# A change to a kernel

A Trainium2 kernel in Tile. Each change is traced through the code before it is run; then its result is given, and at the end why.

## The inputs

From the reference program:

~~~python
D_MODEL = 1024
BATCH = 1
SEQ = 512
DEPTH = 2
BLOCK = 128
HEAD_DIM = 64
N_HEADS_FOX = 16
N_HEADS_DIL = 16
WIDTH_FOX = N_HEADS_FOX * HEAD_DIM
WIDTH_DIL = N_HEADS_DIL * HEAD_DIM
DIL_PATTERNS = ((128, 1), (512, 4), (2048, 16))
N_HEADS_RET = 4
RET_QK_DIM = 256
RET_V_DIM = 512
RET_CHUNK = 128
ROT_BASE = 10000.0
EPS = 1e-6
NEG = -1e30
N_EVEN = (DEPTH + 1) // 2
N_ODD = DEPTH // 2
EVEN_IN = 4 * WIDTH_FOX + N_HEADS_FOX + 4 * WIDTH_DIL
EVEN_MIX = WIDTH_FOX + WIDTH_DIL
ODD_IN = 2 * N_HEADS_RET * RET_QK_DIM + 2 * N_HEADS_RET * RET_V_DIM
ODD_MIX = N_HEADS_RET * RET_V_DIM
kernel_name = "hybrid_fox_dilated_retention_trunk"
f32 = jnp.float32
_drawn_inputs = setup_inputs
def setup_inputs(seed: int = 0) -> dict:
    key = jax.random.key(seed)
    ks = jax.random.split(key, 12)
    x = jax.random.normal(ks[0], (BATCH, SEQ, D_MODEL), f32)
    even_norm = 1.0 + 0.02 * jax.random.normal(ks[1], (N_EVEN, D_MODEL), f32)
    even_w_in = jax.random.normal(ks[2], (N_EVEN, D_MODEL, EVEN_IN), f32) * D_MODEL ** -0.5
    even_b_f = jax.random.uniform(ks[3], (N_EVEN, N_HEADS_FOX), f32, 1.0, 5.0)
    even_w_out = jax.random.normal(ks[4], (N_EVEN, EVEN_MIX, D_MODEL), f32) * EVEN_MIX ** -0.5
    odd_norm = 1.0 + 0.02 * jax.random.normal(ks[5], (N_ODD, D_MODEL), f32)
    odd_w_in = jax.random.normal(ks[6], (N_ODD, D_MODEL, ODD_IN), f32) * D_MODEL ** -0.5
    odd_w_out = jax.random.normal(ks[7], (N_ODD, ODD_MIX, D_MODEL), f32) * ODD_MIX ** -0.5
    final_norm = 1.0 + 0.02 * jax.random.normal(ks[8], (D_MODEL,), f32)
    return {"x": x, "even_norm": even_norm, "even_w_in": even_w_in, "even_b_f": even_b_f,
            "even_w_out": even_w_out, "odd_norm": odd_norm, "odd_w_in": odd_w_in,
            "odd_w_out": odd_w_out, "final_norm": final_norm}
def setup_inputs(seed=0):
    import zlib
    import numpy as np
    out = dict(_drawn_inputs(seed))
    spreads = {}
    factors = {'even_norm': 6.559,
     'final_norm': 8.992,
     'odd_norm': 8.0,
     'odd_w_in': 2.768,
     'odd_w_out': 2.772}
    for name, (base, spread) in spreads.items():
        noise = np.random.default_rng([zlib.crc32(name.encode()), seed]).standard_normal(out[name].shape)
        drawn = base * np.exp(spread * noise) if base else spread * noise
        out[name] = __import__('jax').numpy.asarray(drawn.astype(out[name].dtype))
    for name, factor in factors.items():
        out[name] = (out[name] * factor).astype(out[name].dtype)
    return out
~~~

## The kernel

This version passes the check below. Lines that stand in the diff are not repeated here, as marked.

~~~python
from contextlib import ExitStack
import numpy as np
import concourse.bass as bass
from concourse import mybir
from concourse._compat import with_exitstack
F32 = mybir.dt.float32
F32R = mybir.dt.float32r
AF = mybir.ActivationFunctionType
ALU = mybir.AluOpType
PSUM = bass.MemoryType.PSUM
P = 128
S = 512
D = 1024
KT = D // P
NT = S // P
EPS = 1e-6
MASKED = 1e30
OFF = (0, 128, 384, 768)
OFFT = (0, 512, 896, 1152)
TRI = 1280
def _tables():
    p = np.arange(P)[:, None]
    g = np.arange(S)[None, :]
    ident = np.eye(P, dtype=np.float32)
    d = p - g + 384
    mult = ((d >= 0) & (d <= 128)).astype(np.int64)
    mult += (d >= 0) & (d % 4 == 0)
    mult += (d >= 0) & (d % 16 == 0)
    dil = np.where(mult > 0, -np.log(np.maximum(mult, 1).astype(np.float64)), MASKED).astype(np.float32)
    causal = np.where(np.arange(P)[None, :] <= p, 0.0, MASKED).astype(np.float32)
    half = 128
    inv = (np.float32(1.0) / (np.float32(10000.0) ** np.linspace(0.0, 1.0, half, dtype=np.float32))).astype(np.float32)
    ang = (np.arange(S, dtype=np.float32)[None, :] * inv[:, None]).astype(np.float32)
    rot = np.stack([np.cos(ang.astype(np.float64)), np.sin(ang.astype(np.float64))], axis=1).astype(np.float32)
    lg = np.log1p(-np.power(np.float32(2.0), np.float32(-5.0) - np.arange(4, dtype=np.float32))).astype(np.float32)
    rel = (g - p).astype(np.float64)
    dec = np.where(rel[:, None, :] >= 0,
                   np.exp(lg.astype(np.float64)[None, :, None] * np.maximum(rel, 0.0)[:, None, :]),
                   0.0) / 16.0
    return {"ident": ident, "dil": dil, "causal": causal, "rot": rot, "dec": dec.astype(np.float32)}
@with_exitstack
def trunk(ctx: ExitStack, tc, x, even_norm, even_w_in, even_b_f, even_w_out,
          odd_norm, odd_w_in, odd_w_out, final_norm, ident_d, dil_d, causal_d, rot_d, dec_d, out):
    nc = tc.nc
    pe, act, dve, pool = nc.tensor, nc.scalar, nc.vector, nc.gpsimd
    dma = nc.sync.dma_start
    keep = ctx.enter_context(tc.tile_pool(name="keep", bufs=1))
    wp = ctx.enter_context(tc.tile_pool(name="wp", bufs=3))
    sm = ctx.enter_context(tc.tile_pool(name="sm", bufs=4))
    pp = ctx.enter_context(tc.tile_pool(name="pp", bufs=3, space=PSUM))
    ps_s = ctx.enter_context(tc.tile_pool(name="ps_s", bufs=2, space=PSUM))
    ps_t = ctx.enter_context(tc.tile_pool(name="ps_t", bufs=2, space=PSUM))
    ps_o = ctx.enter_context(tc.tile_pool(name="ps_o", bufs=1, space=PSUM))
    def r32(ap):
        return ap.bitcast(F32)
    xres = keep.tile([P, NT, D], F32, name="xres")
    xT = keep.tile([P, 2, KT, S], F32R, name="xT")
    xsrc = x[0].rearrange("(t p) d -> p t d", p=P)
    for t in range(NT):
# ... lines 60 to 79 stand in the diff
            dve.tensor_tensor(lo, src, r32(hi), ALU.subtract)
# ... lines 81 to 87 stand in the diff
            for k in range(4):
                kt = 4 * q + k
# ... lines 90 to 148 stand in the diff
    with ExitStack() as l0:
        cst = l0.enter_context(tc.tile_pool(name="cst0", bufs=1))
        qp = l0.enter_context(tc.tile_pool(name="qp", bufs=5))
        gp = l0.enter_context(tc.tile_pool(name="gp", bufs=2))
        ap_ = l0.enter_context(tc.tile_pool(name="ap", bufs=4))
        dil = cst.tile([P, S], F32, name="dil")
        dma(out=dil, in_=dil_d)
        causal = cst.tile([P, P], F32, name="causal")
        dma(out=causal, in_=causal_d)
        bf = cst.tile([16, 1], F32, name="bf")
        dma(out=bf, in_=even_b_f.rearrange("o h -> h o"))
        c_th = cst.tile([P, NT, 16], F32, name="c_th")
# ... lines 161 to 167 stand in the diff
            l = cst.tile([P, KT, 16], F32R, name="fwl")
            split(h, l, raw)
# ... lines 170 to 176 stand in the diff
                pe.transpose(zt[:, t, :], z[:, t * P:(t + 1) * P], ident[0:16, 0:16])
            def tl(n):
                return cst.tile([P, NT * 16], F32, tag=n, name=n)
            zz = tl("f_z")
            dve.tensor_copy(zz, zt.rearrange("p t h -> p (t h)"))
            nz = tl("f_nz")
            dve.tensor_scalar(nz, zz, -1.0, None, ALU.mult)
            na = tl("f_na")
            dve.tensor_tensor(na, zz, nz, ALU.min)
            e = tl("f_e")
            act.activation(e, na, AF.Exp)
            den = tl("f_den")
            dve.tensor_scalar(den, e, 2.0, None, ALU.add)
            rec = tl("f_rec")
            dve.reciprocal(rec, den)
            s = tl("f_s")
            dve.tensor_tensor(s, e, rec, ALU.mult)
            s2 = tl("f_s2")
            dve.tensor_tensor(s2, s, s, ALU.mult)
            pol = tl("f_pol")
            dve.tensor_scalar(pol, s2, 1.0 / 21.0, None, ALU.mult)
            for n in (19, 17, 15, 13, 11, 9, 7, 5, 3):
                dve.scalar_tensor_tensor(pol, pol, 1.0 / n, s2, ALU.add, ALU.mult)
            dve.scalar_tensor_tensor(pol, pol, 1.0, s, ALU.add, ALU.mult)
            mz = tl("f_mz")
            dve.tensor_scalar(mz, zz, 0.0, None, ALU.min)
            lf = tl("f_lf")
            dve.scalar_tensor_tensor(lf, pol, -2.0, mz, ALU.mult, ALU.add)
# ... lines 205 to 213 stand in the diff
            for t in range(NT):
# ... lines 215 to 223 stand in the diff
                dma(out=r32(qb[64:128, :, :]), in_=r32(qa[64:128, :, :]))
                dma(out=r32(qb[0:64, 0, :]), in_=r32(qa[64:128, 1, :]))
# ... lines 226 to 333 stand in the diff
        ap1 = l1.enter_context(tc.tile_pool(name="ap1", bufs=2))
        rot = cst.tile([P, 2, S], F32, name="rot")
        dma(out=rot, in_=rot_d)
# ... lines 337 to 411 stand in the diff
    import numpy as _np
    import concourse.bacc as _bacc
    import concourse.tile as _tile
    from concourse import mybir as _mybir
    from concourse.bass_utils import run_bass_kernel_spmd as _run
    nc = _bacc.Bacc("TRN2", target_bir_lowering=False, num_devices=1)
    arrays, args = {}, []
    named = [(name, _np.ascontiguousarray(inputs[name])) for name in _INS] + list(_tables().items())
    for name, a in named:
        arrays[f"in_{name}_dram"] = a
        args.append(nc.dram_tensor(f"in_{name}_dram", a.shape, _mybir.dt.from_np(a.dtype), kind="ExternalInput").ap())
    for i, (shape, dtype) in enumerate(_OUTS):
        dt = _mybir.dt.from_np(_np.dtype(dtype))
        args.append(nc.dram_tensor(f"out_{i}_dram", shape, dt, kind="ExternalOutput").ap())
    with _tile.TileContext(nc) as tc:
        trunk(tc, *args)
    r = _run(nc, [arrays], core_ids=[0])
    got = tuple(r.results[0][f"out_{i}_dram"] for i in range(len(_OUTS)))
    return got[0]
~~~

## The check

Each version is built for the chip and then run in the instruction-level simulator with its race detector on. The run must end, and the outputs must be finite and agree with the reference within bounds. A version can fail by a data race, a semaphore race, a deadlock, NaN or inf, wrong values, a read of memory that it has not written, or a refusal by the build. The simulator fills memory that was never written with NaN and refuses most reads of bytes that still belong to an earlier tile. Tile gives a tile its slot at its first write; tiles of one tag take their slots in the order in which the code first writes them, while other ready work may be reordered; a deadlock over slots is found when the kernel is built. The race detector takes semaphore waits and drains, with what follows from them, as order. Queue order serves between TensorE's matmuls and transposes, except in the row-tile case below; on another engine it does not order a compute instruction's write after an earlier compute instruction's read, whatever the distance. It also counts as data races, when nothing orders them, two engines on one PSUM bank and 32-partition quadrant, reads included; two matmuls from different row tiles of one tiling mode into one bank and quadrant; and two Pool instructions in which different Q7 cores both read or both write the same 16 partitions, the cores being counted from each operand's start partition. A wait on an engine's compute instruction covers its earlier compute instructions. Most reads of SBUF or PSUM bytes last written under another tensor's name are refused, padding included.

## Change 1, to the kernel above

~~~diff
--- before.py
+++ after.py
@@ -60,20 +60,26 @@
         dma(out=xres[:, t, :], in_=xsrc[:, t, :])
     ident = keep.tile([P, P], F32, name="ident")
     dma(out=ident, in_=ident_d)
-    eps = keep.tile([P, 1], F32, name="eps")
-    pool.memset(eps, EPS)
     def norm_gain(g_row):
         g = keep.tile([P, D], F32, tag="gain", name="gain")
         dma(out=g, in_=g_row.partition_broadcast(P))
         return g
+    def rstd_of(v):
+        sd = sm.tile([P, 1], F32, tag="sd", name="sd")
+        act.activation(sd, v, AF.Sqrt)
+        r = sm.tile([P, 1], F32, tag="rs", name="rs")
+        dve.reciprocal(r, sd)
+        e = sm.tile([P, 1], F32, tag="re", name="re")
+        dve.scalar_tensor_tensor(e, r, v, r, ALU.mult, ALU.mult)
+        dve.tensor_scalar(e, e, -0.5, 1.5, ALU.mult, ALU.add)
+        dve.tensor_tensor(r, r, e, ALU.mult)
+        return r
     def rms(t, gain, dst):
         ss = sm.tile([P, 1], F32, tag="ss", name="ss")
         act.activation(dst, xres[:, t, :], AF.Square, accum_out=ss)
-        sd = sm.tile([P, 1], F32, tag="sd", name="sd")
-        act.activation(sd, ss, AF.Sqrt, bias=eps, scale=1.0 / D)
-        rs = sm.tile([P, 1], F32, tag="rs", name="rs")
-        dve.reciprocal(rs, sd)
-        dve.scalar_tensor_tensor(dst, xres[:, t, :], rs, gain, ALU.mult, ALU.mult)
+        v = sm.tile([P, 1], F32, tag="var", name="var")
+        dve.tensor_scalar(v, ss, 1.0 / D, EPS, ALU.mult, ALU.add)
+        dve.scalar_tensor_tensor(dst, xres[:, t, :], rstd_of(v), gain, ALU.mult, ALU.mult)
     def split(hi, lo, src, scale=1.0):
         act.activation(hi, src, AF.Copy, scale=scale)
         if scale == 1.0:
@@ -81,7 +87,7 @@
         else:
             dve.scalar_tensor_tensor(lo, src, scale, r32(hi), ALU.mult, ALU.subtract)
     def norm_transpose(t, gain):
-        xn = sm.tile([P, D], F32, tag="xn", name="xn", bufs=2)
+        xn = wp.tile([P, D], F32, tag="raw", name="xn")
         rms(t, gain, xn)
         for q in range(2):
             ps = ps_t.tile([P, 4, P], F32, tag="t", name="ps_xt")
@@ -90,59 +96,126 @@
                 pe.transpose(ps[:, k, :], xn[:, kt * P:(kt + 1) * P], ident)
             dst = xT[:, :, 4 * q:4 * q + 4, t * P:(t + 1) * P]
             split(dst[:, 0], dst[:, 1], ps)
-    def weights(src, deinterleave=False):
-        kt, n = src.shape[0] // P, src.shape[1]
-        raw = wp.tile([P, kt, n], F32, tag="raw", name="w_raw")
-        dma(out=raw, in_=src.rearrange("(k p) c -> p k c", p=P))
-        h = wp.tile([P, kt, n], F32R, tag="wh", name="w_h")
-        l = wp.tile([P, kt, n], F32R, tag="wl", name="w_l")
-        if deinterleave:
-            r = raw.rearrange("p k (f two) -> p k two f", two=2)
-            h4 = h.rearrange("p k (two f) -> p k two f", two=2)
-            l4 = l.rearrange("p k (two f) -> p k two f", two=2)
-            for e in range(2):
-                split(h4[:, :, e], l4[:, :, e], r[:, :, e])
-        else:
-            split(h, l, raw)
-        return h, l
+    plan, loaded, ready, late = [], [], [], {}
+    def load_next():
+        if plan:
+            src, de = plan.pop(0)
+            raw = wp.tile([P, src.shape[0] // P, src.shape[1]], F32, tag="raw", name="w_raw")
+            dma(out=raw, in_=src.rearrange("(k p) c -> p k c", p=P))
+            loaded.append((raw, de))
+    def split_next():
+        if loaded:
+            raw, de = loaded.pop(0)
+            shape = list(raw.shape)
+            wpool = late["wpool"] if de is None else wp
+            h = wpool.tile(shape, F32R, tag="wh", name="w_h")
+            l = wpool.tile(shape, F32R, tag="wl", name="w_l")
+            if de:
+                r = raw.rearrange("p k (f two) -> p k two f", two=2)
+                h4 = h.rearrange("p k (two f) -> p k two f", two=2)
+                l4 = l.rearrange("p k (two f) -> p k two f", two=2)
+                for e in range(2):
+                    split(h4[:, :, e], l4[:, :, e], r[:, :, e])
+            else:
+                split(h, l, raw)
+            ready.append((h, l))
+        load_next()
+    def weights():
+        split_next()
+        return ready.pop(0)
+    MM = 0.216
     def three(ps, ah, al, bh, bl, first, last):
         pe.matmul(ps, lhsT=ah, rhs=bh, start=first, stop=False)
         pe.matmul(ps, lhsT=ah, rhs=bl, start=False, stop=False)
         pe.matmul(ps, lhsT=al, rhs=bh, start=False, stop=last)
-    def proj_features(w, c0, deinterleave=False):
-        ps = [pp.tile([P, S], F32, tag="p", name=f"pf{b}") for b in range(2)]
-        for kc in range(2):
-            h, l = weights(w[kc * 512:(kc + 1) * 512, c0:c0 + 256], deinterleave)
-            for b in range(2):
-                for k in range(4):
-                    kt = kc * 4 + k
-                    cs = slice(b * P, (b + 1) * P)
-                    three(ps[b], h[:, k, cs], l[:, k, cs], xT[:, 0, kt, :], xT[:, 1, kt, :],
-                          kt == 0, kt == KT - 1)
-        return ps
-    def proj_tokens(w, c0):
-        ps = [pp.tile([P, 2, 256], F32, tag="p", name=f"pt{b}") for b in range(2)]
-        for kc in range(2):
-            h, l = weights(w[kc * 512:(kc + 1) * 512, c0:c0 + 256])
-            for t in range(NT):
-                for k in range(4):
-                    kt = kc * 4 + k
-                    ts_ = slice(t * P, (t + 1) * P)
-                    three(ps[t // 2][:, t % 2, :], xT[:, 0, kt, ts_], xT[:, 1, kt, ts_], h[:, k, :], l[:, k, :],
-                          kt == 0 and t % 2 == 0, kt == KT - 1 and t % 2 == 1)
-        return ps
-    def out_proj(yh, yl, w, r0, nk):
-        for cq in range(2):
-            ws = [weights(w[r0 + 256 * i:r0 + 256 * (i + 1), cq * 512:(cq + 1) * 512]) for i in range(nk // 2)]
-            for t in range(NT):
-                ps = pp.tile([P, 512], F32, tag="p", name="po")
-                for k in range(nk):
-                    h, l = ws[k // 2]
-                    ts_ = slice(t * P, (t + 1) * P)
-                    three(ps, yh[:, k, ts_], yl[:, k, ts_], h[:, k % 2, :], l[:, k % 2, :], k == 0, k == nk - 1)
-                xr = xres[:, t, cq * 512:(cq + 1) * 512]
-                dve.tensor_tensor(xr, ps, xr, ALU.add)
-    win = even_w_in[0]
+    def proj_features(w, c0, done, deinterleave=False):
+        chunks = [(w[kc * 512:(kc + 1) * 512, c0:c0 + 256], deinterleave) for kc in range(2)]
+        def work():
+            ps = [pp.tile([P, S], F32, tag="p", name=f"pf{b}") for b in range(2)]
+            for kc in range(2):
+                h, l = weights()
+                for b in range(2):
+                    for k in range(4):
+                        kt = kc * 4 + k
+                        cs = slice(b * P, (b + 1) * P)
+                        three(ps[b], h[:, k, cs], l[:, k, cs], xT[:, 0, kt, :], xT[:, 1, kt, :],
+                              kt == 0, kt == KT - 1)
+                        if kt == KT - 1:
+                            done(b, ps[b])
+                        yield 3 * MM
+        return chunks, work(), 48 * MM
+    def proj_tokens(w, c0, done):
+        chunks = [(w[kc * 512:(kc + 1) * 512, c0:c0 + 256], False) for kc in range(2)]
+        def work():
+            ps = [pp.tile([P, 2, 256], F32, tag="p", name=f"pt{b}") for b in range(2)]
+            for kc in range(2):
+                h, l = weights()
+                for t in range(NT):
+                    for k in range(4):
+                        kt = kc * 4 + k
+                        ts_ = slice(t * P, (t + 1) * P)
+                        three(ps[t // 2][:, t % 2, :], xT[:, 0, kt, ts_], xT[:, 1, kt, ts_], h[:, k, :], l[:, k, :],
+                              kt == 0 and t % 2 == 0, kt == KT - 1 and t % 2 == 1)
+                        if kt == KT - 1 and t % 2 == 1:
+                            done(t // 2, ps[t // 2])
+                        yield 1.5 * MM
+        return chunks, work(), 48 * MM
+    def out_proj(y, w, r0, nk, by_tile=None):
+        nc_ = nk // 2
+        chunks = [(w[r0 + 256 * i:r0 + 256 * (i + 1), cq * 512:(cq + 1) * 512], None if by_tile and nc_ * cq + i > 2 else False)
+                  for cq in range(2) for i in range(nc_)]
+        def one(t, cq, ws):
+            yh, yl = y()
+            ps = pp.tile([P, 512], F32, tag="p", name="po")
+            for k in range(nk):
+                h, l = ws[k // 2]
+                ts_ = slice(t * P, (t + 1) * P)
+                three(ps, yh[:, k, ts_], yl[:, k, ts_], h[:, k % 2, :], l[:, k % 2, :], k == 0, k == nk - 1)
+                if k == nk - 1:
+                    xr = xres[:, t, cq * 512:(cq + 1) * 512]
+                    dve.tensor_tensor(xr, ps, xr, ALU.add)
+                yield 3 * MM
+        def work():
+            if by_tile is None:
+                for cq in range(2):
+                    ws = [weights() for _ in range(nc_)]
+                    for t in range(NT):
+                        yield from one(t, cq, ws)
+            else:
+                ws = [[weights() for _ in range(nc_)] for cq in range(2)]
+                for t in range(NT):
+                    for cq in range(2):
+                        yield from one(t, cq, ws[cq])
+                    by_tile(t)
+        return chunks, work(), 24 * nk * MM
+    def interleave(steps, fillers):
+        total = sum(f[2] for f in fillers)
+        spent, n = 0.0, len(steps)
+        flow = (c for f in fillers for c in f[1])
+        for i, step in enumerate(steps):
+            step()
+            while spent < total * (i + 1) / n - 0.3:
+                c = next(flow, None)
+                if c is None:
+                    break
+                spent += c
+        for _ in flow:
+            pass
+    win, win1 = even_w_in[0], odd_w_in[0]
+    R = []
+    for hd in range(4):
+        r = dict(hd=hd)
+        qk = [proj_features(win1, c0 + 256 * hd, lambda b, ps, r=r, n=n: late["rotate"](r, n)(b, ps), True)
+              for n, c0 in (("k", 1024), ("q", 0))]
+        v, g = ([proj_tokens(win1, c0 + 512 * hd + 256 * c, lambda b, ps, r=r, n=n, c=c: late[n](r, c)(b, ps))
+                 for c in range(2)] for n, c0 in (("v", 2048), ("g", 4096)))
+        r["proj"] = v + g + qk if hd == 0 else qk + g + v
+        r["out"] = out_proj(lambda r=r: r["y"], odd_w_out[0], 512 * hd, 4,
+                            by_tile=(lambda t: late["final"](t)) if hd == 3 else None)
+        R.append(r)
+    fillers1 = R[0]["proj"] + [f for n in range(4) for f in (([R[n - 1]["out"]] if n else [])
+                                                             + (R[n + 1]["proj"] if n < 3 else []))] + [R[3]["out"]]
+    plan1 = [c for f in fillers1 for c in f[0]]
     gain0 = norm_gain(even_norm[0])
     for t in range(NT):
         norm_transpose(t, gain0)
@@ -161,7 +234,7 @@
         c_dram = l0.enter_context(tc.tile_pool(name="cdram", bufs=1, space=bass.MemoryType.DRAM)).tile(
             [16, S], F32, name="c_dram")
         def forget_gates():
-            c_hs = ap_.tile([16, S], F32, tag="bias", name="c_hs", bufs=1)
+            c_hs = ap_.tile([16, S], F32, tag="bias", name="c_hs", bufs=3)
             raw = cst.tile([P, KT, 16], F32, name="fw")
             dma(out=raw, in_=win[:, 4096:4112].rearrange("(k p) c -> p k c", p=P))
             h = cst.tile([P, KT, 16], F32R, name="fwh")
@@ -170,7 +243,7 @@
             pf = pp.tile([P, S], F32, tag="p", name="pfa")
             for kt in range(KT):
                 three(pf[0:16, :], h[:, kt, :], l[:, kt, :], xT[:, 0, kt, :], xT[:, 1, kt, :], kt == 0, kt == KT - 1)
-            z = ap_.tile([16, S], F32, tag="y", name="fz", bufs=1)
+            z = ap_.tile([16, S], F32, tag="cs", name="fz", bufs=2)
             act.activation(z, pf[0:16, :], AF.Identity, bias=bf, scale=1.0)
             zt = ps_t.tile([P, NT, 16], F32, tag="t", name="ps_zt")
             for t in range(NT):
@@ -205,9 +278,9 @@
             lt = ps_t.tile([16, S], F32, tag="t", name="ps_lt")
             for t in range(NT):
                 pe.transpose(lt[:, t * P:(t + 1) * P], lf[:, t * 16:(t + 1) * 16], ident)
-            lfs = ap_.tile([16, S], F32, tag="tmp", name="lfs", bufs=1)
+            lfs = ap_.tile([16, S], F32, tag="bias", name="lfs", bufs=3)
             dve.tensor_copy(lfs, lt)
-            zero = ap_.tile([16, S], F32, tag="cs", name="zero16", bufs=1)
+            zero = ap_.tile([16, S], F32, tag="cs", name="zero16", bufs=2)
             pool.memset(zero, 0.0)
             dve.tensor_tensor_scan(c_hs, lfs, zero, 0.0, ALU.add, ALU.add)
             ct = ps_t.tile([P, NT, 16], F32, tag="t", name="ps_ct")
@@ -215,9 +288,19 @@
                 pe.transpose(ct[:, t, :], c_hs[:, t * P:(t + 1) * P], ident[0:16, 0:16])
             dve.tensor_scalar(c_th, ct, -1.0, None, ALU.mult)
             dma(out=c_dram, in_=c_hs)
-        def qk_heads(ps, is_q):
-            res = []
-            if is_q:
+        def evac_k(store):
+            def done(b, ps):
+                ka = qp.tile([P, S], F32R, tag="k", name="ka", bufs=6)
+                kb = qp.tile([P, S], F32R, tag="k", name="kb", bufs=6)
+                kl = qp.tile([P, S], F32R, tag="kl", name="kl", bufs=1)
+                split(ka, kl, ps)
+                dma(out=r32(kb[64:128, :]), in_=r32(kl[64:128, :]))
+                dma(out=r32(kb[0:64, :]), in_=r32(ka[64:128, :]))
+                dma(out=r32(ka[64:128, :]), in_=r32(kl[0:64, :]))
+                store.extend([ka, kb])
+            return done
+        def evac_q(store):
+            def done(b, ps):
                 qa = qp.tile([P, 2, S], F32R, tag="q", name="qa")
                 qb = qp.tile([P, 2, S], F32R, tag="q", name="qb")
                 split(qa[:, 0, :], qa[:, 1, :], ps, scale=-0.125)
@@ -226,108 +309,157 @@
                 dma(out=r32(qb[0:64, 1, :]), in_=r32(qa[64:128, 0, :]))
                 dma(out=r32(qa[64:128, 0, :]), in_=r32(qa[0:64, 1, :]))
                 dma(out=r32(qa[64:128, 1, :]), in_=r32(qa[0:64, 0, :]))
-                return qa, qb
-            ka = qp.tile([P, S], F32R, tag="k", name="ka")
-            kb = qp.tile([P, S], F32R, tag="k", name="kb")
-            kl = qp.tile([P, S], F32R, tag="kl", name="kl", bufs=1)
-            split(ka, kl, ps)
-            dma(out=r32(kb[64:128, :]), in_=r32(ka[64:128, :]))
-            dma(out=r32(kb[0:64, :]), in_=r32(kl[64:128, :]))
-            dma(out=r32(ka[64:128, :]), in_=r32(kl[0:64, :]))
-            return ka, kb
-        def group_proj(base):
-            g = {}
-            v = gp.tile([P, NT, 4, P], F32R, tag="v", name="v")
-            for b, ps in enumerate(proj_tokens(win, base["v"])):
+                store.extend([qa, qb])
+            return done
+        def evac_v(store):
+            def done(b, ps):
+                if b == 0:
+                    store.append(gp.tile([P, NT, 4, P], F32R, tag="v", name="v"))
                 src = ps.rearrange("p t (h d) -> p t h d", d=64)
-                vv = v[:, 2 * b:2 * b + 2]
-                for hd in range(4):
-                    hi = slice(0, 64) if hd % 2 == 0 else slice(64, 128)
-                    lo = slice(64, 128) if hd % 2 == 0 else slice(0, 64)
-                    split(vv[:, :, hd, hi], vv[:, :, hd, lo], src[:, :, hd, :])
-            g["v"] = v
-            g["k"] = [t for ps in proj_features(win, base["k"]) for t in qk_heads(ps, False)]
-            g["q"] = [t for ps in proj_features(win, base["q"]) for t in qk_heads(ps, True)]
-            gate = gp.tile([P, 2, S], F32, tag="gate", name="gate")
-            for b, ps in enumerate(proj_features(win, base["g"])):
-                dve.tensor_copy(gate[:, b, :], ps)
-            act.activation(gate, gate, AF.Silu)
-            g["g"] = gate
-            return g
-        def head_attention(q, k, v, hd, bias):
-            st = sm.tile([P, 3, NT], F32, tag="st", name="st")
-            pr = []
-            for i in range(NT):
+                vv = store[0][:, 2 * b:2 * b + 2]
+                split(vv[:, :, 0::2, 0:64], vv[:, :, 0::2, 64:128], src[:, :, 0::2, :])
+                split(vv[:, :, 1::2, 64:128], vv[:, :, 1::2, 0:64], src[:, :, 1::2, :])
+            return done
+        def evac_gate(store):
+            def done(b, ps):
+                if b == 0:
+                    store.append(gp.tile([P, 2, S], F32, tag="gate", name="gate"))
+                dve.tensor_copy(store[0][:, b, :], ps)
+                if b == 1:
+                    act.activation(store[0], store[0], AF.Silu)
+            return done
+        def softmax_block(hs, i):
+            n = P * (i + 1)
+            q, k = hs["q"], hs["k"]
+            ps = ps_s.tile([P, S], F32, tag="s", name="ps_s")
+            qs = slice(i * P, (i + 1) * P)
+            pe.matmul(ps[:, 0:n], lhsT=q[:, 0, qs], rhs=k[:, 0:n], start=True, stop=False)
+            pe.matmul(ps[:, 0:n], lhsT=q[:, 1, qs], rhs=k[:, 0:n], start=False, stop=True)
+            st = sm.tile([P, 3], F32, tag="st", name="st", bufs=8)
+            pi = ap_.tile([P, n], F32, tag=f"p{i}", name="pi", bufs=2)
+            dve.tensor_tensor_reduce(pi[:, 0:n], ps[:, 0:n], hs["bias"](i), 1.0, 3e38, ALU.add, ALU.min,
+                                     st[:, 0:1])
+            act.activation(pi[:, 0:n], pi[:, 0:n], AF.Exp, bias=st[:, 0:1], scale=-1.0, accum_out=st[:, 1:2])
+            dve.reciprocal(st[:, 2:3], st[:, 1:2])
+            pool.tensor_scalar(pi[:, 0:n], pi[:, 0:n], st[:, 2:3], 1.0, ALU.mult, ALU.mult)
+            hs["p"][i] = pi
+        def transpose_block(hs, j):
+            n = S - P * j
+            pt = ps_t.tile([P, S], F32, tag="t", name="ps_pt")
+            for i in range(j, NT):
+                pe.transpose(pt[:, (i - j) * P:(i - j + 1) * P], hs["p"][i][:, j * P:(j + 1) * P], ident)
+            th = ap_.tile([P, S], F32R, tag="pth", name="pth", bufs=3)
+            tl = ap_.tile([P, S], F32R, tag="ptl", name="ptl", bufs=3)
+            split(th[:, 0:n], tl[:, 0:n], pt[:, 0:n])
+            hs["pt"][j] = th, tl
+        def pv_block(hs, j):
+            n = S - P * j
+            if j == 0:
+                hs["o"] = ps_o.tile([P, S], F32, tag="o", name="ps_o")
+            po, v = hs["o"], hs["v"][:, j, hs["hd"], :]
+            th, tl = hs["pt"][j]
+            pe.matmul(po[:, j * P:S], lhsT=v, rhs=th[:, 0:n], start=(j == 0), stop=False)
+            pe.matmul(po[:, j * P:S], lhsT=v, rhs=tl[:, 0:n], start=False, stop=(j == NT - 1))
+        def finish_head(hs):
+            g, (pair, e), po = hs["g"], divmod(hs["hd"], 2), hs["o"]
+            if e == 0:
+                g["y"] = ap_.tile([P, S], F32, tag="y", name="y", bufs=1)
+                g["tmp"] = ap_.tile([P, S], F32, tag="tmp", name="tmp", bufs=1)
+                if pair == 0:
+                    g["yh"] = gp.tile([P, 2, S], F32R, tag="yh", name="yh")
+                    g["yl"] = gp.tile([P, 2, S], F32R, tag="yl", name="yl")
+            y, tmp = g["y"], g["tmp"]
+            stay, move = (slice(0, 64), slice(64, 128)) if e == 0 else (slice(64, 128), slice(0, 64))
+            act.activation(tmp[stay, :], po[move, :], AF.Copy)
+            dve.tensor_tensor(y[stay, :], po[stay, :], tmp[stay, :], ALU.add)
+            if e == 1:
+                pool.tensor_tensor(y, y, g["gate"][0][:, pair, :], ALU.mult)
+                split(g["yh"][:, pair, :], g["yl"][:, pair, :], y)
+        def fox_bias(head):
+            made = {}
+            def make(i):
+                if "cs" not in made:
+                    made["cs"] = ap_.tile([P, S], F32, tag="cs", name="cs", bufs=2)
+                    dma(out=made["cs"], in_=c_dram[head, :].partition_broadcast(P))
                 n = P * (i + 1)
-                ps = ps_s.tile([P, S], F32, tag="s", name="ps_s")
-                qs = slice(i * P, (i + 1) * P)
-                pe.matmul(ps[:, 0:n], lhsT=q[:, 0, qs], rhs=k[:, 0:n], start=True, stop=False)
-                pe.matmul(ps[:, 0:n], lhsT=q[:, 1, qs], rhs=k[:, 0:n], start=False, stop=True)
-                pi = ap_.tile([P, S], F32, tag="p", name="pi")
-                dve.tensor_tensor_reduce(pi[:, 0:n], ps[:, 0:n], bias(i), 1.0, 3e38, ALU.add, ALU.min,
-                                         st[:, 0, i:i + 1])
-                act.activation(pi[:, 0:n], pi[:, 0:n], AF.Exp, bias=st[:, 0, i:i + 1], scale=-1.0,
-                               accum_out=st[:, 1, i:i + 1])
-                dve.reciprocal(st[:, 2, i:i + 1], st[:, 1, i:i + 1])
-                pool.tensor_scalar(pi[:, 0:n], pi[:, 0:n], st[:, 2, i:i + 1], 1.0, ALU.mult, ALU.mult)
-                pr.append(pi)
-            po = ps_o.tile([P, S], F32, tag="o", name="ps_o")
-            for j in range(NT):
-                n = S - P * j
-                pt = ps_t.tile([P, S], F32, tag="t", name="ps_pt")
-                for i in range(j, NT):
-                    pe.transpose(pt[:, (i - j) * P:(i - j + 1) * P], pr[i][:, j * P:(j + 1) * P], ident)
-                th = ap_.tile([P, S], F32R, tag="pth", name="pth", bufs=3)
-                tl = ap_.tile([P, S], F32R, tag="ptl", name="ptl", bufs=3)
-                split(th[:, 0:n], tl[:, 0:n], pt[:, 0:n])
-                pe.matmul(po[:, j * P:S], lhsT=v[:, j, hd, :], rhs=th[:, 0:n], start=(j == 0), stop=False)
-                pe.matmul(po[:, j * P:S], lhsT=v[:, j, hd, :], rhs=tl[:, 0:n], start=False, stop=(j == NT - 1))
-            return po
-        def group_attention(g, bias_of):
-            yh = gp.tile([P, 2, S], F32R, tag="yh", name="yh")
-            yl = gp.tile([P, 2, S], F32R, tag="yl", name="yl")
-            for pair in range(2):
-                y = ap_.tile([P, S], F32, tag="y", name="y", bufs=1)
-                tmp = ap_.tile([P, S], F32, tag="tmp", name="tmp", bufs=1)
-                for e in range(2):
-                    hd = 2 * pair + e
-                    po = head_attention(g["q"][hd], g["k"][hd], g["v"], hd, bias_of(hd))
-                    keep_, move = (slice(0, 64), slice(64, 128)) if e == 0 else (slice(64, 128), slice(0, 64))
-                    act.activation(tmp[keep_, :], po[move, :], AF.Copy)
-                    dve.tensor_tensor(y[keep_, :], po[keep_, :], tmp[keep_, :], ALU.add)
-                pool.tensor_tensor(y, y, g["g"][:, pair, :], ALU.mult)
-                split(yh[:, pair, :], yl[:, pair, :], y)
-            return yh, yl
-        def fox_bias(head):
-            cs = ap_.tile([P, S], F32, tag="cs", name="cs", bufs=1)
-            dma(out=cs, in_=c_dram[head, :].partition_broadcast(P))
-            bias = ap_.tile([P, TRI], F32, tag="bias", name="bias", bufs=1)
-            for i in range(NT):
-                n = P * (i + 1)
-                ct = c_th[:, i, head:head + 1]
-                row = bias[:, OFF[i]:OFF[i] + n]
-                pool.tensor_scalar(row, cs[:, 0:n], 1.0, ct, ALU.mult, ALU.add)
+                row = ap_.tile([P, S], F32, tag="bias", name="bias", bufs=3)
+                pool.tensor_scalar(row[:, 0:n], made["cs"][:, 0:n], 1.0, c_th[:, i, head:head + 1],
+                                   ALU.mult, ALU.add)
                 pool.tensor_tensor(row[:, n - P:n], row[:, n - P:n], causal, ALU.add)
-            return lambda i: bias[:, OFF[i]:OFF[i] + P * (i + 1)]
+                made[i] = row[:, 0:n]
+            return make, made.__getitem__
         def dil_bias(head):
-            return lambda i: dil[:, 384 - P * i:S]
-        groups = []
-        for j in range(4):
-            groups.append((dict(q=4112 + 256 * j, k=5136 + 256 * j, v=6160 + 256 * j, g=7184 + 256 * j),
-                           dil_bias, 0, 1024 + 256 * j))
-        for j in range(4):
-            groups.append((dict(q=256 * j, k=1024 + 256 * j, v=2048 + 256 * j, g=3072 + 256 * j),
-                           fox_bias, 4 * j, 256 * j))
-        for n, (base, bias, h0, r0) in enumerate(groups):
-            if n == 3:
-                forget_gates()
-            g = group_proj(base)
-            yh, yl = group_attention(g, lambda hd: bias(h0 + hd))
-            out_proj(yh, yl, even_w_out[0], r0, 2)
-    win1 = odd_w_in[0]
-    gain1 = norm_gain(odd_norm[0])
-    for t in range(NT):
-        norm_transpose(t, gain1)
+            return (lambda i: None), (lambda i: dil[:, 384 - P * i:S])
+        G = []
+        for base, bias, h0, r0 in (
+                [((4112 + 256 * j, 5136 + 256 * j, 6160 + 256 * j, 7184 + 256 * j), dil_bias, 0, 1024 + 256 * j)
+                 for j in range(4)] +
+                [((256 * j, 1024 + 256 * j, 2048 + 256 * j, 3072 + 256 * j), fox_bias, 4 * j, 256 * j)
+                 for j in range(4)]):
+            g = dict(q=[], k=[], v=[], gate=[], r0=r0, heads=[])
+            cq, ck, cv, cg = base
+            g["proj"] = [proj_tokens(win, cv, evac_v(g["v"])), proj_features(win, cg, evac_gate(g["gate"])),
+                         proj_features(win, ck, evac_k(g["k"])), proj_features(win, cq, evac_q(g["q"]))]
+            g["out"] = out_proj(lambda g=g: (g["yh"], g["yl"]), even_w_out[0], r0, 2)
+            for hd in range(4):
+                make, get = bias(h0 + hd)
+                g["heads"].append(dict(g=g, hd=hd, make=make, bias=get, p={}, pt={}))
+            G.append(g)
+        heads = [h for g in G for h in g["heads"]]
+        def gates():
+            forget_gates()
+            yield 6.0
+        def last_tile(t):
+            if t == 0:
+                late["gain1"] = norm_gain(odd_norm[0])
+            norm_transpose(t, late["gain1"])
+        G[7]["out"] = out_proj(lambda: (G[7]["yh"], G[7]["yl"]), even_w_out[0], G[7]["r0"], 2, by_tile=last_tile)
+        order = []
+        for n in range(8):
+            f = []
+            if n == 2:
+                f.append(([], gates(), 6.0))
+            nxt = G[n + 1]["proj"] if n < 7 else []
+            f += nxt[:1]
+            if n:
+                f.append(G[n - 1]["out"])
+            f += nxt[1:]
+            order.append(f)
+        for f in G[0]["proj"] + [f for fs in order for f in fs] + [G[7]["out"]]:
+            plan.extend(f[0])
+        plan.extend(plan1)
+        def step(hn, k):
+            def go():
+                ahead = 4 * hn + k + 2
+                if ahead < 4 * len(heads) and hn < len(heads):
+                    heads[ahead // 4]["make"](3 - ahead % 4)
+                if hn < len(heads):
+                    hs = heads[hn]
+                    hs["q"], hs["k"] = hs["g"]["q"][hs["hd"]], hs["g"]["k"][hs["hd"]]
+                    hs["v"] = hs["g"]["v"][0]
+                    softmax_block(hs, 3 - k)
+                if 0 <= hn - 1 < len(heads):
+                    transpose_block(heads[hn - 1], k)
+                if k == 0:
+                    if 0 <= hn - 2:
+                        pv_block(heads[hn - 2], 3)
+                        finish_head(heads[hn - 2])
+                elif 0 <= hn - 1 < len(heads):
+                    pv_block(heads[hn - 1], k - 1)
+            return go
+        load_next()
+        load_next()
+        split_next()
+        for f in G[0]["proj"]:
+            for _ in f[1]:
+                pass
+        for n in range(8):
+            steps = [step(hn, k) for hn in range(4 * n, 4 * n + 4) for k in range(4)]
+            if n == 7:
+                steps += [step(32, k) for k in range(4)] + [step(33, 0)]
+            interleave(steps, order[n])
+        for _ in G[7]["out"][1]:
+            pass
     with ExitStack() as l1:
         cst = l1.enter_context(tc.tile_pool(name="cst1", bufs=1))
         hp = l1.enter_context(tc.tile_pool(name="hp", bufs=1))
@@ -337,75 +469,101 @@
         cos, sin = rot[:, 0, :], rot[:, 1, :]
         dec = cst.tile([P, 4, S], F32, name="dec")
         dma(out=dec, in_=dec_d)
-        def rotated(c0, tag):
-            x1, x2 = proj_features(win1, c0, deinterleave=True)
-            hi = hp.tile([P, 2, S], F32R, tag=tag + "h", name=tag + "h", bufs=1)
-            lo = hp.tile([P, 2, S], F32R, tag=tag + "l", name=tag + "l", bufs=1)
-            t = [ap1.tile([P, S], F32, tag=f"rt{i}", name=f"rt{i}", bufs=1) for i in range(4)]
-            dve.tensor_tensor(t[0], x1, cos, ALU.mult)
-            dve.tensor_tensor(t[2], x1, sin, ALU.mult)
-            dve.tensor_tensor(t[1], x2, sin, ALU.mult)
-            dve.tensor_tensor(t[3], x2, cos, ALU.mult)
-            pool.tensor_tensor(t[0], t[0], t[1], ALU.subtract)
-            pool.tensor_tensor(t[2], t[2], t[3], ALU.add)
-            split(hi[:, 0, :], lo[:, 0, :], t[0])
-            split(hi[:, 1, :], lo[:, 1, :], t[2])
-            return hi, lo
-        for hd in range(4):
-            vh = hp.tile([P, NT, S], F32R, tag="vh", name="vh")
-            vl = hp.tile([P, NT, S], F32R, tag="vl", name="vl")
-            for c in range(2):
+        def rotate_done(r, which):
+            def done(b, ps):
+                if b == 0:
+                    r["t"] = [ap1.tile([P, S], F32, tag=f"rt{i}", name=f"rt{i}", bufs=1) for i in range(4)]
+                    dve.tensor_tensor(r["t"][0], ps, cos, ALU.mult)
+                    dve.tensor_tensor(r["t"][2], ps, sin, ALU.mult)
+                    return
+                t = r["t"]
+                hi = hp.tile([P, 2, S], F32R, tag=which + "h", name=which + "h")
+                lo = hp.tile([P, 2, S], F32R, tag=which + "l", name=which + "l")
+                dve.tensor_tensor(t[1], ps, sin, ALU.mult)
+                dve.tensor_tensor(t[3], ps, cos, ALU.mult)
+                pool.tensor_tensor(t[0], t[0], t[1], ALU.subtract)
+                pool.tensor_tensor(t[2], t[2], t[3], ALU.add)
+                split(hi[:, 0, :], lo[:, 0, :], t[0])
+                split(hi[:, 1, :], lo[:, 1, :], t[2])
+                r[which] = hi, lo
+            return done
+        def v_done(r, c):
+            def done(b, ps):
+                if b == 0 and c == 0:
+                    r["v"] = (hp.tile([P, NT, S], F32R, tag="vh", name="vh"),
+                              hp.tile([P, NT, S], F32R, tag="vl", name="vl"))
                 cs = slice(256 * c, 256 * (c + 1))
-                for b, ps in enumerate(proj_tokens(win1, 2048 + 512 * hd + 256 * c)):
-                    split(vh[:, 2 * b:2 * b + 2, cs], vl[:, 2 * b:2 * b + 2, cs], ps)
-            gate = hp.tile([P, NT, S], F32, tag="gate1", name="gate1", bufs=2)
-            for c in range(2):
+                split(r["v"][0][:, 2 * b:2 * b + 2, cs], r["v"][1][:, 2 * b:2 * b + 2, cs], ps)
+            return done
+        def g_done(r, c):
+            def done(b, ps):
+                if b == 0 and c == 0:
+                    r["g"] = hp.tile([P, NT, S], F32, tag="gate1", name="gate1", bufs=2)
                 cs = slice(256 * c, 256 * (c + 1))
-                for b, ps in enumerate(proj_tokens(win1, 4096 + 512 * hd + 256 * c)):
-                    dve.tensor_copy(gate[:, 2 * b:2 * b + 2, cs], ps)
-            act.activation(gate, gate, AF.Silu)
-            kh, kl = rotated(1024 + 256 * hd, "k")
-            qh, ql = rotated(256 * hd, "q")
-            ah = hp.tile([P, TRI], F32R, tag="ah", name="ah")
-            al = hp.tile([P, TRI], F32R, tag="al", name="al")
-            for j in range(NT):
-                n = S - P * j
-                ps = ps_s.tile([P, S], F32, tag="s", name="ps_a")
-                for e in range(2):
-                    three(ps[:, 0:n], kh[:, e, j * P:(j + 1) * P], kl[:, e, j * P:(j + 1) * P],
-                          qh[:, e, j * P:S], ql[:, e, j * P:S], e == 0, e == 1)
-                a = ap1.tile([P, S], F32, tag="a", name="a")
-                dve.tensor_tensor(a[:, 0:n], ps[:, 0:n], dec[:, hd, 0:n], ALU.mult)
-                split(ah[:, OFFT[j]:OFFT[j] + n], al[:, OFFT[j]:OFFT[j] + n], a[:, 0:n])
-            yh = hp.tile([P, 4, S], F32R, tag="y1h", name="y1h")
-            yl = hp.tile([P, 4, S], F32R, tag="y1l", name="y1l")
-            for i in range(NT):
-                po = ps_o.tile([P, S], F32, tag="o", name="ps_r")
-                for j in range(i + 1):
-                    c = OFFT[j] + (i - j) * P
-                    three(po, ah[:, c:c + P], al[:, c:c + P], vh[:, j, :], vl[:, j, :], j == 0, j == i)
-                stt = sm.tile([P, 6], F32, tag="bn", name="bn")
-                dve.bn_stats(stt, po)
-                mv = sm.tile([P, 2], F32, tag="mv", name="mv")
-                dve.bn_aggr(mv, stt)
-                sd = sm.tile([P, 1], F32, tag="sd", name="sd1")
-                act.activation(sd, mv[:, 1:2], AF.Sqrt, bias=eps, scale=1.0)
-                rs = sm.tile([P, 1], F32, tag="rs", name="rs1")
-                dve.reciprocal(rs, sd)
-                yn = ap1.tile([P, S], F32, tag="yn", name="yn")
-                dve.tensor_scalar(yn, po, mv[:, 0:1], rs, ALU.subtract, ALU.mult)
-                pool.tensor_tensor(yn, yn, gate[:, i, :], ALU.mult)
-                pt = ps_t.tile([P, 4, P], F32, tag="t", name="ps_yt")
-                for k in range(4):
-                    pe.transpose(pt[:, k, :], yn[:, k * P:(k + 1) * P], ident)
-                split(yh[:, :, i * P:(i + 1) * P], yl[:, :, i * P:(i + 1) * P], pt)
-            out_proj(yh, yl, odd_w_out[0], 512 * hd, 4)
-    gainf = norm_gain(final_norm)
-    dst = out[0].rearrange("(t p) d -> p t d", p=P)
-    for t in range(NT):
-        o = sm.tile([P, D], F32, tag="xn", name="o", bufs=2)
-        rms(t, gainf, o)
-        dma(out=dst[:, t, :], in_=o)
+                dve.tensor_copy(r["g"][:, 2 * b:2 * b + 2, cs], ps)
+                if b == 1 and c == 1:
+                    act.activation(r["g"], r["g"], AF.Silu)
+            return done
+        def scores(r, j):
+            n = S - P * j
+            (kh, kl), (qh, ql) = r["k"], r["q"]
+            if j == 0:
+                r["a"] = (hp.tile([P, TRI], F32R, tag="ah", name="ah"), hp.tile([P, TRI], F32R, tag="al", name="al"))
+            ps = ps_s.tile([P, S], F32, tag="s", name="ps_a")
+            for e in range(2):
+                three(ps[:, 0:n], kh[:, e, j * P:(j + 1) * P], kl[:, e, j * P:(j + 1) * P],
+                      qh[:, e, j * P:S], ql[:, e, j * P:S], e == 0, e == 1)
+            a = ap1.tile([P, S], F32, tag="a", name="a")
+            dve.tensor_tensor(a[:, 0:n], ps[:, 0:n], dec[:, r["hd"], 0:n], ALU.mult)
+            split(r["a"][0][:, OFFT[j]:OFFT[j] + n], r["a"][1][:, OFFT[j]:OFFT[j] + n], a[:, 0:n])
+        def retain(r, i):
+            (ah, al), (vh, vl) = r["a"], r["v"]
+            po = ps_o.tile([P, S], F32, tag="o", name="ps_r")
+            for j in range(i + 1):
+                c = OFFT[j] + (i - j) * P
+                three(po, ah[:, c:c + P], al[:, c:c + P], vh[:, j, :], vl[:, j, :], j == 0, j == i)
+            stt = sm.tile([P, 6], F32, tag="bn", name="bn")
+            dve.bn_stats(stt, po)
+            mv = sm.tile([P, 2], F32, tag="mv", name="mv")
+            dve.bn_aggr(mv, stt)
+            v = sm.tile([P, 1], F32, tag="var", name="var1")
+            dve.tensor_scalar(v, mv[:, 1:2], EPS, None, ALU.add)
+            yn = ap1.tile([P, S], F32, tag="yn", name="yn")
+            dve.tensor_scalar(yn, po, mv[:, 0:1], rstd_of(v), ALU.subtract, ALU.mult)
+            pool.tensor_tensor(yn, yn, r["g"][:, i, :], ALU.mult)
+            r["yn", i] = yn
+        def y_block(r, i):
+            if i == 0:
+                r["y"] = (hp.tile([P, 4, S], F32R, tag="y1h", name="y1h"), hp.tile([P, 4, S], F32R, tag="y1l", name="y1l"))
+            pt = ps_t.tile([P, 4, P], F32, tag="t", name="ps_yt")
+            for k in range(4):
+                pe.transpose(pt[:, k, :], r["yn", i][:, k * P:(k + 1) * P], ident)
+            split(r["y"][0][:, :, i * P:(i + 1) * P], r["y"][1][:, :, i * P:(i + 1) * P], pt)
+        def steps_of(r):
+            f = [(scores, 0), (scores, 1), (retain, 0), (scores, 2), (retain, 1), (y_block, 0), (scores, 3),
+                 (retain, 2), (y_block, 1), (retain, 3), (y_block, 2), (y_block, 3)]
+            return [lambda fn=fn, i=i: fn(r, i) for fn, i in f]
+        late.update(wpool=l1.enter_context(tc.tile_pool(name="wlast", bufs=1)), rotate=rotate_done, v=v_done, g=g_done)
+        for f in R[0]["proj"]:
+            for _ in f[1]:
+                pass
+        for n in range(4):
+            fill = []
+            if n:
+                fill.append(R[n - 1]["out"])
+            if n < 3:
+                fill += R[n + 1]["proj"]
+            interleave(steps_of(R[n]), fill)
+        dst = out[0].rearrange("(t p) d -> p t d", p=P)
+        def final(t):
+            if t == 0:
+                late["gain"] = norm_gain(final_norm)
+            o = wp.tile([P, D], F32, tag="raw", name="o")
+            rms(t, late["gain"], o)
+            dma(out=dst[:, t, :], in_=o)
+        late["final"] = final
+        for _ in R[3]["out"][1]:
+            pass
 _INS = ['x', 'even_norm', 'even_w_in', 'even_b_f', 'even_w_out', 'odd_norm', 'odd_w_in', 'odd_w_out', 'final_norm']
 _OUTS = [((1, 512, 1024), 'float32')]
 def kernel(**inputs):
~~~

### Trace

1. Hunks in order.
 - `eps` is removed; `rstd_of` and a `var` tag are added in `sm`.
 - `xn` moves to the `raw` tag of `wp`.
 - Weight loading becomes the queue `plan`/`loaded`/`ready`. The projections become generators costed in `MM`. `interleave` mixes them with steps, and layer 1 is planned ahead.
 - `forget_gates` changes tags: `bias` (3 slots) and `cs` (2).
 - `evac_k/q/v/gate` replace `qk_heads` and `group_proj`. Tag `k` gets 6 slots, and the `kb` halves are swapped.
 - Attention is split into `softmax_block`, `transpose_block`, `pv_block` and `finish_head`. `order` places the fillers and `step(hn, k)` pipelines the heads.
 - Layer 1 gets the same treatment, with pool `wlast` and `final`.

2. `rstd_of`: `v` is written by `dve.tensor_scalar` before `act.activation(sd, v, AF.Sqrt)`. With r ≈ v^-1/2, `e = r*v*r`, then `-0.5*e+1.5`, then `r*e`, a Newton step. It is correct, and EPS is added before the root. All operands are SBUF F32. Closed.

3. `evac_k`: does the new half order break the product? In `qb`, slot 0 is [lo; hi] and slot 1 is [hi; lo], from `qb[64:128] <- qa[64:128]`, `qb[0:64,0] <- qa[64:128,1]` and `qb[0:64,1] <- qa[64:128,0]`. New `kb` is [kh; kl]. Slot 0 gives lo·kh + hi·kl, and slot 1 gives hi·kh + lo·kl. The sum holds all four terms, so the swap is harmless. `ka[64:128]` is overwritten only after the copy that reads it, in code order.

4. Weight queue: two `load_next` and one `split_next` leave 2 loaded, 1 ready. Each `weights()` splits one, loads one and pops one, so the state stays 2 and 1. `plan` is extended with `G[0]`, each `order[n]`, `G[7]["out"]`, then `plan1`, which is the consumption order. `raw` holds 2 prefetched tiles of 3, leaving one for `xn`. For `R[3]["out"]` only index 3 has `de=None`, and `late["wpool"]` is set by then. Closed.

5. Space in layer 0, bytes per partition.
 - `keep`: 16384+32768+512+4096 = 53760.
 - `wp`: 9×4096 = 36864.
 - `sm`: about 1152.
 - `qp`: 20480+12288+2048 = 34816.
 - `gp`: 16384+8192+8192+8192 = 40960.
 - `ap`: 10240+6144+6144+6144+4096+2048+2048 = 36864.
 - `cst0`: 2048+512+32+256+1536+2816 = 7200.

 The sum is 211616, against about 208 KiB = 212992 usable in the Trainium skill's SBUF page. It fits, narrowly. PSUM is 3+2+2+1 = 8 banks, all used and none over.

6. Pipeline of a head. In `step(hn, k)`, softmax of head hn runs at k = 0..3, and transposes of head hn-1 at the same k. `pv_block(heads[hn-1], k-1)` covers blocks 0..2 at k = 1..3. Block 3 and `finish_head(heads[hn-2])` come at k = 0. So head h finishes in `step(h+2, 0)`. The last head of group n-1 is 4n-1, and it finishes in `step(4n+1, 0)`. In group n's list that is index i = 4.

7. What does that finish write? `split(g["yh"][:, pair, :], ...)` runs only for `e == 1`. Head 4n-3 (pair 0) finishes in the previous group's list, at `step(4n-1, 0)`, and writes `yh[:, 0, :]`. Pair 1 is written only by head 4n-1, at i = 4 of group n.

8. Does the out-projection of group n-1 come after i = 4? Take n = 1. `f += nxt[:1]`, then `f.append(G[n - 1]["out"])`, then three more. The total is 5×48×0.216 = 51.84, so 3.24 per step. Fill runs `while spent < total * (i + 1) / n - 0.3`, with its own n = 16.
 - i = 0: limit 2.94, i = 1: 6.18, i = 2: 9.42, all inside the V projection, which costs 32×0.324 = 10.368.
 - i = 3: limit 12.66. V ends at 10.368, which is below it, so the out generator starts. It emits t = 0, k = 0 (spent 11.016), t = 0, k = 1 (11.664), t = 1, k = 0 (12.312), t = 1, k = 1 (12.96), then stops.

 The k = 1 matmuls read `yh[:, 1, ts_]` and `yl[:, 1, ts_]`. `y()` raises no KeyError, because the tiles were made for pair 0.

9. Who writes those bytes before this read? Only head 3 writes pair 1 of group 0, at i = 4, after the fill of i = 3. In code order the read precedes the only write. Tile derives dependencies from the order of accesses, so the later `split` is made to wait for the matmul, not the reverse. On every schedule the stationary operand is read from a half that nothing has written under this tile. The slot is the first `yh` slot of a pool opened in the first block, so the half was never filled.

10. Is it repeated? For n = 2 the gates add 6.0, the share is 3.615, and V ends at 16.368. The limit at i = 3 is 14.16, so out starts only at i = 4, after the finish; that group is sound. For n = 3..6 the n = 1 arithmetic returns. For n = 7 the only filler is `G[6]["out"]`: 10.368 over 21 steps. The limit at i = 1 is 0.687, above the 0.648 already spent, so k = 1 is emitted at i = 1, three steps before the finish. By then those slots have held earlier groups' data.

11. Could the build stop first over slots? At n = 1 the third `v` tile is first written at i = 2, while group 0's `v` is read until i = 4 by `pv_block`. Those matmuls need `pth`, `ps_t` and `ps_o`, none of which wait on the new `v`, and other ready work may pass. `p` has a third bank for the out-projection, whose evacuation needs only DVE. For `q` with 5 slots, the first `done` falls at (192+36)/240 = 95 %, i = 15, after all softmax of the group. For `k` with 6 slots, the second `done` comes near 80 %, with heads 0 and 1 finished by i = 7. No cycle is found.

12. Layer 1: `steps_of(R[n])` emits all `y_block`s before `R[n]["out"]` is a filler, so the fault of step 8 does not recur there. `final` is set before `R[3]["out"]` is run.

13. Weighing: the space is narrow but closes, and no slot cycle was found. The certain fault is the out-projection of group 0 reading pair 1 of `yh`/`yl` one step before `finish_head` writes it. The memory there would be NaN fill, so NaN is the consequence; the cause met first is the read of never-written memory. The forecast is a failure by that read.

Verdict before the run: it reads memory that it has not written, or goes out of bounds (chance of passing: 4 in 100).

### Result

The version read memory that it had not written, or went out of bounds.

~~~text
RuntimeError: Attempt to read data for sbuf tensor yh_889 (id: 123) accessed memory that's uninitialized
~~~

## Trying a fix

Steps 8 to 10 already found this fault: yh_889 in the message is a `yh` tile whose pair 1 the out-projection reads before `finish_head` writes it at i = 4. A repair has to start `G[n - 1]["out"]` after that step in every list, n = 7 included.

~~~diff
--- before.py
+++ after.py
@@ -421,8 +421,8 @@
                 f.append(([], gates(), 6.0))
             nxt = G[n + 1]["proj"] if n < 7 else []
-            f += nxt[:1]
+            f += nxt[:2] if nxt else [([], iter([4.0]), 4.0)]
             if n:
                 f.append(G[n - 1]["out"])
-            f += nxt[1:]
+            f += nxt[2:]
             order.append(f)
         for f in G[0]["proj"] + [f for fs in order for f in fs] + [G[7]["out"]]:
~~~

Out now starts past 20.736 at n = 1 and 3 to 6 (limit 12.66 at i = 3, 19.14 at i = 5), past 26.736 at n = 2, and past 4.0 at n = 7 (limit 2.44 at i = 3, first passed at i = 6). Plan and lists share `order`; K and Q keep their places. The next gate tile is first written at i = 5, after the old one's last use. No space is added. A hidden slot cycle or race elsewhere is the remaining risk. Chance of passing: 77 in 100.

The patched version passed the check.

The run confirms the new order for layer 0 as a whole; the move of the gate projection and the placeholder of cost 4.0 at n = 7 were not tested apart, and the patched version was not run on a chip. The patch cures the fault. It gives up overlap: at n = 7 no out-projection work fills steps 0 to 5. "The next gate tile is first written at i = 5" holds for n = 1 and 3 to 6 only; at n = 0 and n = 2 it is i = 6.

## Why change 1 failed

The rule that decides the case is that Tile takes dependencies from the order of the accesses in the code: a read emitted before its write is not made to wait for it, and the later write waits for the read instead. Before the change, `group_attention` returned `yh` and `yl` with both pairs written, and only then was `out_proj` called, so no cost figure could move the read ahead. What a chip would do was not run.

The trace in hindsight. Steps 6 to 10 decided it, and their numbers hold when recounted, the escape of n = 2 and the early read of n = 7 included. The failing result came from a version that had been built, which settles the narrow space sum of step 5 and the slot question of step 11 for it. The patched version changes the order and passed as well, so no slot cycle arose there either.

To carry over. When work is interleaved by a cost budget, compute the step at which each filler is first emitted and compare it with the step that emits the last write of what it reads, including the group with fewest fillers.
